# A change to a kernel

A Trainium2 kernel in raw Bass. Each change is traced through the code before it is run; then its result is given, and at the end why.

## The inputs

From the reference program:

~~~python
D_MODEL = 1024
BATCH = 1
SEQ = 128
DEPTH = 1
DEC_BATCH = 1
DEC_SEQ = 512
PAST_LEN = 128
GRID_W = 64
CONV_WIDTH = D_MODEL // 2
DN_HEADS = 4
DN_DK = (D_MODEL // 2) // DN_HEADS
DN_DV = (D_MODEL // 2) // DN_HEADS
DN_KEY = DN_HEADS * DN_DK
DN_VAL = DN_HEADS * DN_DV
CHUNK = 64
D_FF = 2816
N_MOD = 9
EPS = 1e-6
PROJ_DIM = 3 * CONV_WIDTH + 2 * DN_KEY + 2 * DN_VAL + 4 * DN_HEADS
SPLITS = [CONV_WIDTH, 2 * CONV_WIDTH, 3 * CONV_WIDTH,
          3 * CONV_WIDTH + 2 * DN_KEY + DN_VAL,
          3 * CONV_WIDTH + 2 * DN_KEY + 2 * DN_VAL]
kernel_name = "hybrid_conv_gdn_macaron_diffusion_step"
_drawn_inputs = setup_inputs
def setup_inputs(seed: int = 0) -> dict:
    key = jax.random.key(seed)
    ks = jax.random.split(key, 24)
    nrm = lambda k, shape, s: jax.random.normal(k, shape, jnp.float32) * s
    gain = lambda k, shape: 1.0 + 0.02 * jax.random.normal(k, shape, jnp.float32)
    dt = jnp.exp(jax.random.uniform(ks[15], (DEPTH, 2, DN_HEADS), jnp.float32,
                                    np.log(1e-3), np.log(1e-1)))
    return {
        "x_prompt": nrm(ks[0], (BATCH, SEQ, D_MODEL), 1.0),
        "x_sample": nrm(ks[1], (DEC_BATCH, DEC_SEQ, D_MODEL), 1.0),
        "state_dn_fwd": nrm(ks[2], (DEC_BATCH, DEPTH, DN_HEADS, DN_DK, DN_DV), 1.0),
        "state_dn_bwd": nrm(ks[3], (DEC_BATCH, DEPTH, DN_HEADS, DN_DK, DN_DV), 1.0),
        "c": nrm(ks[4], (DEC_BATCH, D_MODEL), 1.0),
        "c_ctx": nrm(ks[5], (D_MODEL,), 1.0),
        "w_ada": nrm(ks[6], (DEPTH, D_MODEL, N_MOD * D_MODEL), 0.5 * D_MODEL ** -0.5),
        "b_ada": nrm(ks[7], (DEPTH, N_MOD * D_MODEL), 0.02),
        "norm_ffn1": gain(ks[8], (DEPTH, D_MODEL)),
        "w_ffn1_in": nrm(ks[9], (DEPTH, D_MODEL, 2 * D_FF), D_MODEL ** -0.5),
        "w_ffn1_out": nrm(ks[10], (DEPTH, D_FF, D_MODEL), D_FF ** -0.5),
        "norm_mix": gain(ks[11], (DEPTH, D_MODEL)),
        "w_mix_in": nrm(ks[12], (DEPTH, D_MODEL, PROJ_DIM), D_MODEL ** -0.5),
        "conv_w": nrm(ks[13], (DEPTH, 3, CONV_WIDTH), 3 ** -0.5),
        "dn_conv_w": nrm(ks[14], (DEPTH, 3, 2 * DN_KEY + DN_VAL), 3 ** -0.5),
        "dn_a_log": jnp.log(jax.random.uniform(ks[16], (DEPTH, 2, DN_HEADS), jnp.float32, 1.0, 16.0)),
        "dn_dt_bias": dt + jnp.log(-jnp.expm1(-dt)),
        "dn_norm": gain(ks[17], (DEPTH, DN_DV)),
        "w_mix_out": nrm(ks[18], (DEPTH, CONV_WIDTH + DN_VAL, D_MODEL), (CONV_WIDTH + DN_VAL) ** -0.5),
        "norm_ffn2": gain(ks[19], (DEPTH, D_MODEL)),
        "w_ffn2_in": nrm(ks[20], (DEPTH, D_MODEL, 2 * D_FF), D_MODEL ** -0.5),
        "w_ffn2_out": nrm(ks[21], (DEPTH, D_FF, D_MODEL), D_FF ** -0.5),
        "norm_final": gain(ks[22], (D_MODEL,)),
    }
def setup_inputs(seed=0):
    import zlib
    import numpy as np
    out = dict(_drawn_inputs(seed))
    spreads = {}
    factors = {'state_dn_bwd': 2.887,
     'norm_ffn1': 8.0,
     'dn_norm': 64.0,
     'norm_ffn2': 21.738,
     'norm_final': 7.935}
    for name, (base, spread) in spreads.items():
        noise = np.random.default_rng([zlib.crc32(name.encode()), seed]).standard_normal(out[name].shape)
        drawn = base * np.exp(spread * noise) if base else spread * noise
        out[name] = __import__('jax').numpy.asarray(drawn.astype(out[name].dtype))
    for name, factor in factors.items():
        out[name] = (out[name] * factor).astype(out[name].dtype)
    return out
~~~

## The kernel

This version passes the check below. Parts that the changes do not touch are left out, as marked.

~~~python
from contextlib import ExitStack
import numpy as np
import concourse.bass as bass
from concourse import mybir
F32 = mybir.dt.float32
F32R = mybir.dt.float32r
BF16 = mybir.dt.bfloat16
ALU = mybir.AluOpType
ACT = mybir.ActivationFunctionType
P = 128
D = 1024
KD = D // P
# ... lines 13 to 24 left out
HEADS = 4
# ... lines 26 to 30 left out
BS = 16
# ... lines 32 to 34 left out
GROUPS_DN = 2 * NC
HPL = BPC * (BS * P + BS)
PREP0 = 11
# ... lines 38 to 43 left out
U_MI = U_F1O + 3 * KD
U_MO = U_MI + 28
# ... lines 46 to 51 left out
A_MI = A_F1O + KD
A_MO = A_MI + 28
# ... lines 54 to 62 left out
NCONST = C_ROW + 8
# ... lines 64 to 84 left out
def hybrid_layer(nc, x_prompt, x_sample, state_f, state_b, c, c_ctx, w_ada, b_ada, norm1, w1i, w1o, norm_mix,
# ... lines 86 to 88 left out
    with ctx:
        sem = lambda name: ctx.enter_context(nc.semaphore(name))
        place = {"at": 16512}
        def sb(name, shape, dt, at=None):
            size = int(np.prod(shape[1:])) * (2 if dt == BF16 else 4)
            if at is None:
                at = place["at"]
                place["at"] += (size + 31) // 32 * 32
            return nc.alloc_sbuf_tensor_at(name, shape, dt, offset=at)
        x = sb("x", [P, KD, T], F32)
        at_h = place["at"]
        h_hi = sb("h_hi", [P, KD, T + 2], F32R)
        h_lo = sb("h_lo", [P, KD, T + 2], F32R)
        at_g = place["at"]
# ... lines 103 to 119 left out
        ident = sb("ident", [P, P], F32)
# ... lines 121 to 139 left out
        B = 4 * T
# ... lines 141 to 160 left out
        Xm = sb("Xm", [P, HEADS, P], F32, at=at_g + 36 * B + 2048)
# ... lines 162 to 166 left out
        rows = sb("rows", [P, 8], F32, at=off)
# ... lines 168 to 173 left out
        spots = [at_g + 24 * B + 2048 * i for i in range(10)]
        per = lambda name: [sb(f"{name}{d}", [P, HEADS, P], F32, at=spots.pop(0)) for d in range(2)]
        DT = per("DT")
        Erow, LTp, QKp, qgp = per("Erow"), per("LTp"), per("QKp"), per("qgp")
        spots = [at_g + 20 * B + 2048 * i for i in range(2)]
        kep = per("kep")
        sub = {name: sb("sub_" + name, [P, BS, BS], F32, at=at_g + 32 * B + 1024 * i)
               for i, name in enumerate(("u", "n", "x", "xt", "tmp", "mask"))}
        x_of = (sub["x"], sub["x"], sb("sub_x2", [P, BS, BS], F32, at=at_ssq))
# ... lines 183 to 195 stand in the diff
        keep = lambda name, n: nc.dram_tensor(name, [NC, 2, n], F32).ap()
        d_lt = nc.dram_tensor("d_lt", [(NC + 1) // 2, 2 * HEADS * HPL], F32).ap()
        d_qk, d_qg, d_ke = keep("d_qk", P * CW), keep("d_qg", P * CW), keep("d_ke", P * CW)
        d_sel = nc.dram_tensor("d_sel", [(NC + 1) // 2, 2 * 4 * P * HEADS * BS], F32).ap()
# ... lines 200 to 204 left out
        w3_hi = sb("w3_hi", [P, KD * P], F32R, at=at_h + 6 * 4 * (T + 2) + 16)
        w3_lo = sb("w3_lo", [P, KD * P], F32R, at=at_h + 4 * (KD + 6) * (T + 2) + 16)
# ... lines 207 to 241 left out
        ps = [ctx.enter_context(nc.psum_tensor(f"ps{i}", [P, 512], F32)) for i in range(8)]
# ... lines 243 to 251 left out
        in_wab, in_tri, in_lev = in_x[0:3]
        WAB_IN, TRI_IN, LEV_IN, S_IN = 16 + 16, 16 + 80, 16 + 48, 16 + 16
# ... lines 254 to 256 left out
        hi_ready, lo_ready, mm_done = sem("hi_ready"), sem("lo_ready"), sem("mm_done")
# ... lines 258 to 282 left out
        cc_rdy, u_rdy, uc_rdy, y_rdy, z_rdy = (sem(n) for n in ("cc_rdy", "u_rdy", "uc_rdy", "y_rdy", "z_rdy"))
        wab_h, wab_rdy, ab_mm, ab_ev = (sem(n) for n in (
            "wab_h", "wab_rdy", "ab_mm", "ab_ev"))
        tok_tr, tok_evA, tok_evB = sem("tok_tr"), sem("tok_evA"), sem("tok_evB")
# ... lines 287 to 290 left out
        x_mm, xm_rdy, tr_mm, tt_mm, t_rdy, lev_rdy = (sem(n) for n in (
            "x_mm", "xm_rdy", "tr_mm", "tt_mm", "t_rdy", "lev_rdy"))
        t0_rdy, r0_rdy = (lambda n: (lev_rdy, 7 * n + 1)), (lambda n: (lev_rdy, 7 * n + 3))
        q_rdy, nt_rdy = (lambda n, i: (lev_rdy, 7 * n + 4 + i)), (lambda n, m: (lev_rdy, 7 * n + (2, 6, 7)[m]))
        re_rdy, rc_rdy, eq_rdy, e_rdy, wa_rdy, wc_rdy, ls_rdy = (sem(n) for n in (
# ... lines 296 to 303 left out
        xg_rdy, y_tr, y_ev, y_fin, out_done = (sem(n) for n in (
            "xg_rdy", "y_tr", "y_ev", "y_fin", "out_done"))
# ... lines 306 to 336 left out
        def _(sp):
# ... lines 338 to 385 left out
            def load_pair(f, s, q, cols):
                for b in range(2):
                    dst = raw_of(f, s, q)[:, b, :].rearrange("p (k f) -> p k f", k=KD)
# ... lines 389 to 418 left out
            def pack(b):
# ... lines 420 to 423 left out
                for d in range(2):
                    for odd in range(2):
                        p0 = 64 * d + m * odd
# ... lines 427 to 543 left out
            for t in range(NC):
                sp.wait_ge(*((y_fin, 1), (y_ev, KD + 1), (y_fin, 2), (y_ev, KD + 3), (y_fin, 3))[t])
                dst = y_prompt[0] if t == 0 else y_sample[0, (t - 1) * P:t * P, :]
# ... lines 547 to 549 left out
        def _(pe):
# ... lines 551 to 566 left out
            def acc_wait(a_half, slot):
                if not (isinstance(a_half, int) and a_half == 0):
                    pe.wait_ge(acc_free[slot], a_half)
# ... lines 570 to 635 left out
            def first_pair():
# ... lines 637 to 658 left out
                for s in range(2):
# ... lines 660 to 666 left out
                    last.then_inc(mm_done, 1)
            def swiglu_in(i, u0, a0, after=(lambda: None, lambda: None)):
                for b in range(2):
                    acc_wait(a0 // 2 + i, b)
# ... lines 671 to 676 left out
            for s in range(3):
                for half in range(2):
                    one, two = ada_steps(s, half)
# ... lines 680 to 695 left out
            def seven(f, s, q):
                X, Y, Z, W = xyzw[q]
# ... lines 698 to 700 left out
                if early:
                    acc_wait(A_OUT[f] // 2 - 2 + (1 if first else 2), 0)
# ... lines 703 to 709 left out
                if early:
                    acc_wait(A_OUT[f] // 2 - 2 + (1 if first else 2), 1)
# ... lines 712 to 744 left out
            def swiglu_out(u0, a0, g0, g_hi, g_lo, before=lambda j: None, after=lambda j: None, upto=KD):
                for j in range(upto):
                    s = j % 2
                    before(j)
                    acc_wait(a0 // 2 + j // 2, s)
# ... lines 750 to 754 left out
            hs = lambda t, h: t[:, h * P:h * P + P]
# ... lines 756 to 800 left out
            def tokens(t):
                if t == 0:
                    pe.wait_ge(qs_rdy, 12)
                    for d in range(2):
                        pe.wait_ge(dt_rdy[d], NC)
                for isv in range(2):
                    if t > 0:
                        pe.wait_ge((tok_evA, tok_evB)[isv], t)
                    for h in range(HEADS):
                        last = pe.transpose(ps[5 if isv else 4 if t < 2 else 1][:, h * P:h * P + P],
                                            qkv[:, (8 if isv else 4) + h, t * P:t * P + P], ident[:, :])
                    last.then_inc(tok_tr, 1)
            bank = [[ps[4 * d + i] for i in range(4)] for d in range(2)]
            x_bank, u_bank, t_bank = ps[3], ps[7], ps[0]
            def level_x(n, m):
                pe.wait_ge(*nt_rdy(n, m))
                if m == 0:
                    pe.wait_ge(*t0_rdy(n))
                else:
                    pe.wait_ge(t_rdy, 2 * n + m)
# ... lines 821 to 829 stand in the diff
            acc_wait(A_MI // 2, 1)
            unit(U_MI + 1, 1, KD, h_hi, h_lo, 1)
            spread(1)
            for n in range(2, 28):
                if n == 2:
                    unit(U_MI + n, 0, KD, h_hi, h_lo, 2)
                else:
                    acc_wait(A_MI // 2 + n // 2, n % 2)
# ... lines 838 to 844 stand in the diff
                        i = HEADS * t + n - 3
                        last = pe.matmul(ps[4][:, i:i + 1], ss[:, n - 3, t * P:t * P + P], ones[:, :], start=True, stop=True)
                    last.then_inc(ssm, 1)
                if n == 7:
                    pe.wait_ge(wab_rdy, 1)
                    pe.wait_ge(ss_rdy, 1)
                    for k in range(KD):
                        for i, m in enumerate((h_hi, h_lo)):
# ... lines 853 to 871 left out
                if 0 <= g + 1 < GROUPS_DN:
                    row(*divmod(g + 1, 2))
                if n == 25:
                    tokens(0)
                if n == 26:
                    tokens(1)
                    for d in range(2):
# ... lines 879 to 903 stand in the diff
                if n == 1:
                    pe.wait_ge(in_s[d], S_IN)
                for h in range(HEADS):
                    last = pe.matmul(hs(bank[d][1], h), ke[d][:, h, :], s_in[:, h, :], start=True, stop=True)
                last.then_inc(w_mm[d], 1)
            def v_product(n, d):
                pe.wait_ge(wa_rdy, 2 * n + d + 1)
                pe.wait_ge(wc_rdy, 2 * n + d + 1)
# ... lines 912 to 917 left out
            def s_product(n, d):
                pe.wait_ge(vn_rdy[d], n + 1)
                pe.wait_ge(kg_rdy[d], n + 1)
                for h in range(HEADS):
                    last = pe.matmul(hs(bank[d][1], h), kg[d][:, h, :], VN[d][:, h, :], start=True, stop=True)
                last.then_inc(s_mm[d], 1)
            def o_product(n, d, half):
                s_in = s_of(n, d)
                pe.wait_ge(vn_rdy[d], n + 1)
                pe.wait_ge(in_qk[d], 16 * (2 * n + 1))
                if n > 0:
                    pe.wait_ge(o_read[d], n - d)
                for h in range(2 * half, 2 * half + 2):
                    if n == 0:
                        last = pe.matmul(hs(bank[0][2], h), VN[d][:, h, :], QK[d][:, h, :], start=d == 0 and h == 0, stop=d == 1,
                                         skip_group_check=True)
                    else:
                        last = pe.matmul(hs(bank[d][2], h), VN[d][:, h, :], QK[d][:, h, :], start=True, stop=False)
                    if n > 0:
                        last = pe.matmul(hs(bank[d][2], h), s_in[:, h, :], qg[d][:, h, :], start=False, stop=True)
                if half == 1:
                    last.then_inc(o_mm[d], 1)
            def o_squares(i):
                pe.wait_ge(oq_rdy, HEADS + i + 1)
                if i == 0:
                    pe.wait_ge(wa_rdy, 2 * NC)
# ... lines 944 to 960 left out
            for n in range(-1, NC):
                nx, more = n + 1, n < NC - 1
# ... lines 963 to 968 left out
                if n == NC - 1:
                    o_squares(0)
                    for d in range(2):
# ... lines 972 to 990 stand in the diff
                        w_product(nx, 0, s_of(nx, 0))
                    else:
                        tokens(3)
                    turn_r(nx, 1)
                    if n >= 0:
                        w_product(nx, 1, s_of(nx, 1))
                    else:
                        tokens(4)
                    level_x(nx, 2)
# ... lines 1000 to 1006 left out
            def pair_tile(k, wait=None, units=(0, 1)):
# ... lines 1008 to 1010 left out
                for s in units:
# ... lines 1012 to 1016 left out
                    if k == KD - 1:
                        last.then_inc(mm_done, 1)
            def mix_out(j):
                s = 2 if j == 2 else j % 2
                pe.wait_ge(lo_ready, U_MO + j + 1)
# ... lines 1022 to 1028 left out
                last.then_inc(mm_done, 1)
            o_squares(2)
            pe.wait_ge(lo_ready, U_MO + 2)
# ... lines 1032 to 1046 left out
            for j in range(2, KD):
                if j > 2:
                    acc_wait(A_MO // 2 + j // 2, j % 2)
                mix_out(j)
            acc_wait(A_F2I // 2, 0)
            unit(U_F2I, 0, KD, h_hi, h_lo, 0, h_wait=lambda k: (h_rdy, 2 * KD + k + 1))
            sum_squares(2)
            acc_wait(A_F2I // 2, 1)
            unit(U_F2I + 1, 1, KD, h_hi, h_lo, 1, between=lambda k: spread(2) if k == 3 else None)
            unit(U_F2I + 2, 0, KD, h_hi, h_lo, 2)
            acc_wait(A_F2I // 2 + 1, 1)
# ... lines 1058 to 1071 left out
            def part(u, slot, to, t0, t1, k0, k1, start, stop):
# ... lines 1073 to 1078 left out
                last.then_inc(mm_done, 1)
# ... lines 1080 to 1085 left out
            acc_wait(A_F2O // 2 + 3, 1)
# ... lines 1087 to 1089 left out
            acc_wait(A_F2O // 2 + 4, 0)
# ... lines 1091 to 1101 left out
        def _(act):
            def split_hi(u, slot, kt, u_half, first=False):
                act.wait_ge(w_in[slot], 16 * u_half + 16)
                if not first:
                    act.wait_ge(mm_done, u - 1)
                nc.scalar.activation(w_hi[:, slot, 0:kt * P], w_raw[:, slot, 0:kt * P], ACT.Copy
                                     ).then_inc(hi_ready, 1)
            act.dma_start(ident[:, :], consts[:, C_ID:C_ID + P]).then_inc(in_id, 16)
# ... lines 1110 to 1124 left out
            nc.scalar.activation(vec[:, :], ps[0][:, 0:NROWS], ACT.Copy).then_inc(vec_rdy, 1)
            nc.scalar.activation(bada[:, :], ps[0][:, P:P + 9 * KD], ACT.Copy).then_inc(vec_rdy, 1)
            act.wait_ge(misc_set, 5)
            act.wait_ge(sq_rdy, NC)
            nc.scalar.activation(rms[:, :], rms[:, :], ACT.Sqrt, bias=eps[:, :], scale=1.0 / D).then_inc(rt_rdy, 1)
# ... lines 1130 to 1138 left out
            def ada_out(n, width):
# ... lines 1140 to 1142 left out
                nc.scalar.activation(ada_r[:, 0:width], adap[:, 0:width], ACT.Copy).then_inc(ada_row, 1)
# ... lines 1144 to 1147 left out
            def spread_out(m):
                act.wait_ge(sum_mm, 2 * m + 1)
                nc.scalar.activation(rinv[:, 0:4 * P], ps[4][:, :], ACT.Copy)
                nc.scalar.activation(rinv[:, 4 * P:T], ps[5][:, 0:P], ACT.Copy).then_inc(r_rdy, 1)
            def gained_hi(m, k):
                act.wait_ge(gain_rdy, 1 + k // 4 if m == 0 else 4)
                for i, t0, t1 in GROUPS:
                    last = nc.scalar.activation(h_hi[:, k, t0:t1], x[:, k, t0:t1], ACT.Identity,
                                                scale=gain[:, m, k, i:i + 1])
# ... lines 1157 to 1181 left out
            def normed(f, k):
                act.wait_ge(*n_rdy(f, k))
                for i, t0, t1 in GROUPS:
                    last = nc.scalar.activation(hf[:, k, t0:t1], xn[k % 2][:, t0:t1], ACT.Identity,
                                                scale=gain[:, 2 * f, k, i:i + 1], bias=mod[:, 6 * KD * f + k, i:i + 1])
                last.then_inc(vhi, 1)
            def part_hi(f, i, v, src):
                if i < 4:
                    act.wait_ge(*tsum(f, i))
                nc.scalar.activation(v[0][:, :, :], src, ACT.Copy).then_inc(vhi, 1)
# ... lines 1192 to 1204 left out
            def operand_hi(s, p, w, src):
                nc.scalar.activation(w[0][:, :], src, ACT.Copy).then_inc(oh_rdy, 1)
# ... lines 1207 to 1222 left out
            def seven(f, s, q, prep=True, before_c11=lambda: None):
                X, Y, Z, W = xyzw[q]
# ... lines 1225 to 1231 left out
                nc.scalar.activation(p1, X, ACT.Copy).then_inc(act_ev, 1)
                hi_last(f, s, q, ((mm_done, U_OUT[f]),) * 2 if first else ((pr_done, 7 * s - 1), (pr_done, 7 * s)))
                if first:
                    part_hi(f, 5, B21, hf[:, 4:KD, 0:TH])
                    part_hi(f, 6, B22, hf[:, 4:KD, TH:T])
                    for i in range(2):
                        act.wait_ge(*tl_rdy(f, 4))
                        nc.scalar.activation(B11[i][:, :, :], b11_g[i][:, :, :].bitcast(F32), ACT.Copy).then_inc(vhi, 1)
# ... lines 1240 to 1247 left out
            def halve_hi(f, k):
# ... lines 1249 to 1253 left out
                nc.scalar.activation(g2_hi[:, k, :], g32[:, k, :], ACT.Copy).then_inc(gh_rdy, 1)
# ... lines 1255 to 1312 left out
            flat = lambda t: t[:, :, :].rearrange("p h j -> p (h j)")
# ... lines 1314 to 1317 left out
            def tok(t):
                act.wait_ge(tok_tr, 2 * t + 1)
                if t == 0:
                    act.wait_ge(st_lt, 16 * NC)
                    for d in range(2):
                        act.wait_ge(st_qk[d], 16 * (3 * NC - 2))
                nc.scalar.activation(ktok[:, t, :], ps[4 if t < 2 else 1][:, :], ACT.Copy).then_inc(tok_evA, 1)
            def x_out(n, m):
# ... lines 1326 to 1332 stand in the diff
                return last
            for n in range(28):
                evicted = (acc_free[n % 2], A_MI // 2 + n // 2 + 1)
                if n == 4:
                    act.wait_ge(in_wab, WAB_IN)
                    nc.scalar.activation(wab_2[:, :, 0, :], wab[:, :, :], ACT.Copy).then_inc(wab_h, 1)
# ... lines 1339 to 1347 left out
                if n == PREP0:
                    act.wait_ge(dve_g, 2)
                    nc.scalar.activation(gsm["gl"][:, :, :, :], gsm["gt"][:, :, :, :], ACT.Exp)
                    nc.scalar.activation(gsm["kgs"][:, :, :, :], gsm["t2"][:, :, :, :], ACT.Exp).then_inc(act_g, 1)
                if n == 26:
                    tok(0)
# ... lines 1354 to 1359 stand in the diff
                    act.wait_ge(row_rdy[d], m + 1)
                    if m > 1:
                        act.wait_ge(qg_rdy[d], m - 1)
                    nc.scalar.activation(flat(Erow[d]), ps[4 + d][:, :], ACT.Exp).then_inc(erow_rdy[d], 1)
                g -= 1
                if 0 <= g < GROUPS_DN:
# ... lines 1366 to 1379 left out
                if n < CONV0:
# ... lines 1381 to 1384 left out
                    biased(cc, ACT.Identity).then_inc(pb_rdy, 1)
# ... lines 1386 to 1388 left out
                    nc.scalar.activation(cv[:, :], cc[:, :], ACT.Identity, scale=tap).then_inc(cv_rdy, 1)
# ... lines 1390 to 1394 left out
                elif n >= Z_0:
# ... lines 1396 to 1399 left out
                    nc.scalar.activation(zs[:, k, :], zs[:, k, :], ACT.Copy, scale=vec[:, R_DNN:R_DNN + 1]
                                         ).then_inc(z_rdy, 1)
                elif n % 3 == 0:
                    act.wait_ge(*evicted)
                    if n == CONV0:
                        act.wait_ge(uc_rdy, 12)
# ... lines 1406 to 1428 stand in the diff
                    "p (h j) -> p h j", h=HEADS), ACT.Copy).then_inc(o_read[d], 1)
            def first_state(d):
                act.wait_ge(s_mm[d], 1)
                nc.scalar.activation(flat(Sb[d]), ps[4 * d + 1][:, :], ACT.Copy).then_inc(s_rdy[d], 1)
# ... lines 1433 to 1437 left out
            act.wait_ge(in_lev, LEV_IN)
            for n in range(-1, NC):
                nx = n + 1
# ... lines 1441 to 1451 stand in the diff
                        tok(3)
                    if n > 0 and o_first(n, 0):
                        o_out(n, 0)
                    if n == 3:
                        split_hi(U_MO, 0, KD, U_MO // 2)
                    t_out(nx, 1)
                    if n < 0:
                        tok(4)
                    w_out(nx)
                    x_out(nx, 2)
# ... lines 1462 to 1472 left out
                if n in (1, 2):
                    act.wait_ge(y_rdy, 4)
                    for k in (2 * n - 2, 2 * n - 1):
                        nc.scalar.activation(yc_hi[:, k, :], yc[:, k, :], ACT.Copy).then_inc(yh_rdy, 1)
# ... lines 1477 to 1488 left out
            act.wait_ge(w_in[0], 16 * ((U_MO + 2) // 2) + 16)
            nc.scalar.activation(w3_hi[:, :], w_raw[:, 0, :], ACT.Copy).then_inc(hi_ready, 1)
# ... lines 1491 to 1524 left out
            def scale_x(j, t0=0, t1=T):
                if j > 1:
                    act.wait_ge(y_tr, j - 1)
                nc.scalar.activation(xg[:, j % 2, t0:t1], x[:, j, t0:t1], ACT.Identity,
                                     scale=vec[:, R_NF + j:R_NF + j + 1]).then_inc(xg_rdy, 1)
            def copy_y(j):
                act.wait_ge(y_tr, j + 1)
                nc.scalar.activation(yo[:, 0:4, j * P:j * P + P], ps[6][:, :].rearrange("p (t f) -> p t f", t=4), ACT.Copy)
                nc.scalar.activation(yo[:, 4, j * P:j * P + P], ps[7][:, 0:P], ACT.Copy).then_inc(y_ev, 1)
            def copy_last(i, t0, t1, bank):
                act.wait_ge(y_tr, KD + i)
                nc.scalar.activation(yo[:, t0:t1, P * (KD - 1):], bank[:, 0:(t1 - t0) * P].rearrange(
                    "p (t f) -> p t f", t=t1 - t0), ACT.Copy).then_inc(y_ev, 1)
# ... lines 1538 to 1541 left out
            def scale_row(i, t):
                act.wait_ge(r_rdy, 7 + i)
                act.wait_ge(y_ev, KD + 2 * i)
                nc.scalar.activation(yo[:, t, :], yo[:, t, :], ACT.Copy, scale=rfin[:, t:t + 1]).then_inc(y_ev, 1)
# ... lines 1546 to 1570 left out
        def _(dve):
# ... lines 1572 to 1662 left out
            def gate_first(f, i):
                dve.wait_ge(acc_free[1], A_IN[f] // 2 + i + 1)
                dve.wait_ge(sa_rdy, i + (SA0[f] + 1))
                dst = g32[:, i, :] if isinstance(i, int) else g32[:, bass.ds(i, 1), :].rearrange("p a t -> p (a t)")
# ... lines 1667 to 1701 left out
            def gate_pair(f, s):
# ... lines 1703 to 1706 left out
                dst = g32[:, i, :] if isinstance(i, int) else g32[:, bass.ds(i, 1), :].rearrange("p a t -> p (a t)")
                nc.vector.tensor_tensor(dst, sa[:, 0:T], pn[:, 0:T], ALU.mult).then_inc(gp_rdy, 1)
            def seven(f, s, q, prep=True, before_c21=lambda: None):
                X, Y, Z, W = xyzw[q]
# ... lines 1711 to 1832 left out
            def residual(m, j, done, a_slot, n):
                dve.wait_ge(mm_done, done)
# ... lines 1835 to 1874 left out
            def gates_first():
# ... lines 1876 to 1886 left out
                for d in range(2):
                    nc.vector.tensor_scalar(G["t3"][:, d], ab4[:, 2 * d + 1], -1.0, None, ALU.mult).then_inc(ab_ev, 1)
# ... lines 1889 to 1912 left out
            def prepare(i, d):
# ... lines 1914 to 1926 left out
                nc.vector.tensor_tensor(flat(QKp[d]), ps[7][:, :], flat(DT[d]), ALU.mult).then_inc(qk_rdy[d], 1)
                if d == 1 and i % 2 == 0:
                    for e in range(2):
                        dve.wait_ge(lt_rdy[e], i + 1)
                    if i == 0:
                        nc.vector.tensor_tensor(flat(LTp[1]), flat(LTp[1]), flat(LTp[0]), ALU.add).then_inc(ls_rdy, 1)
                    else:
                        for e in range(2):
                            nc.vector.tensor_tensor(flat(LTp[e]), flat(LTp[e]), flat(LTp[3 - e]), ALU.add).then_inc(ls_rdy, 1)
            def sub_start(b):
# ... lines 1937 to 1945 left out
                nc.vector.tensor_tensor(neg[half:P, :, :], u[half:P, :, :].rearrange("p a b -> p b a"),
                                        mask[half:P, :, :], ALU.mult).then_inc(u_read, 1)
                link(nc.vector.tensor_scalar(xs[:, :, :], mask[:, :, :], 0.0, None, ALU.max))
            def sub_rows(j1, j0, b=0):
                neg, xs, tmp = sub["n"], x_of[b], sub["tmp"]
                for j in range(j1, j0 - 1, -1):
                    w = BS - 1 - j
                    link(nc.vector.tensor_tensor(
                        tmp[:, 0:w, 0:w], neg[:, j:j + 1, j + 1:BS].to_broadcast([P, w, w]),
                        xs[:, j + 1:BS, j + 1:BS].rearrange("p k i -> p i k"), ALU.mult))
                    link(nc.vector.tensor_reduce(xs[:, j, j + 1:BS], tmp[:, 0:w, 0:w], mybir.AxisListType.X, ALU.add))
# ... lines 1957 to 1961 left out
            def tok(t):
                dve.wait_ge(tok_tr, 2 * t + 2)
                if t == 0:
                    dve.wait_ge(st_lt, 16 * NC)
                    for d in range(2):
# ... lines 1967 to 1972 stand in the diff
                    nc.vector.tensor_tensor(wab_2[:, :, 1, :], wab[:, :, :], wab_2[:, :, 0, :].bitcast(F32), ALU.subtract
                                            ).then_inc(wab_rdy, 1)
                if n == 6:
                    dve.wait_ge(in_tri, TRI_IN)
                    nc.vector.tensor_copy(negb[:, :, :], negf[:, :, :])
                    link(nc.vector.tensor_copy(identb[:, :], ident[:, :]))
                if n == 9:
                    gates_first()
                if 0 <= n - PREP0 - 2 < GROUPS_DN:
                    prepare(*divmod(n - PREP0 - 2, 2))
# ... lines 1983 to 1993 left out
                if 9 <= n <= PREP0:
                    for t in range(2 * (n - 9), min(2 * (n - 9) + 2, NC)):
                        kt = qkv[:, 4:8, t * P:t * P + P]
                        dve.wait_ge(k_mm, t + 1)
                        nc.vector.tensor_tensor(kt, kt, ps[4 + t % 2][:, :].rearrange("p (h j) -> p h j", h=HEADS), ALU.mult
                                                ).then_inc(qn_rdy, 1)
                if n == 26:
                    tok(0)
                    sub_rows(3, 0)
                    sub_end()
# ... lines 2004 to 2010 stand in the diff
                elif n <= 12:
                    dve.wait_ge(pb_rdy, n)
                elif n > Z_0:
                    dve.wait_ge(z_rdy, 2 * (n - Z_0 - 1) + 1)
                elif n % 3 == 0:
                    dve.wait_ge(y_rdy, (n - CONV0) // 3)
                elif n % 3 == 1:
# ... lines 2018 to 2043 left out
                elif n % 3 == 2:
                    m = (n - CONV0) // 3
                    dve.wait_ge(acc_free[n % 2], A_MI // 2 + n // 2 + 1)
                    shifted(yc[:, m, :], cv).then_inc(y_rdy, 1)
# ... lines 2048 to 2060 left out
                if n == 24:
                    sub_start(1)
                    sub_rows(BS - 2, 9)
                if n == 25:
                    sub_rows(8, 4)
# ... lines 2066 to 2068 left out
            def o_add(i):
                c0 = ODONE[i]
                dve.wait_ge(osq_rdy, i + 1)
                if i == 0:
# ... lines 2073 to 2093 stand in the diff
                for d in range(2):
# ... lines 2095 to 2101 stand in the diff
                if n == 0:
                    dve.wait_ge(act_g, 5)
                beta4 = G["beta"][:, d, chunk(n, d), :].rearrange("p (h a) -> p h a", a=1).to_broadcast([P, HEADS, P])
                nc.vector.tensor_tensor(VN[d][:, :, :], b3(bank[d][1]), beta4, ALU.mult).then_inc(vn_rdy[d], 1)
# ... lines 2106 to 2120 left out
            def o_out(n, d):
                c0 = chunk(n, d)
                dve.wait_ge(o_mm[d], n + 1)
                dst = ot[:, :, c0 * P:c0 * P + P]
                dve.wait_ge(o_read[1 - d], NC - c0 if d == 0 else c0 + 1)
                nc.vector.tensor_tensor(dst, dst, b3(bank[d][2]), ALU.add).then_inc(o_read[d], 1)
            dve.wait_ge(in_lev, LEV_IN)
            for n in range(-1, NC):
                nx, more = n + 1, n < NC - 1
                if n >= 0:
                    for d in range(2):
                        new_v(n, d)
                if n == NC - 1:
# ... lines 2134 to 2144 stand in the diff
                    update(nx, 1)
                    if n == 3:
                        split_lo(U_MO, 0, KD)
                    if n < 0:
                        tok(3)
                        sub_rows(6, 6, 2)
                    else:
                        for d in range(2):
                            v_less(nx, d)
# ... lines 2154 to 2179 left out
            def o_scale(i):
# ... lines 2181 to 2185 left out
                nc.vector.tensor_tensor(oc, oc, b3(ps[4 + i % 3]), ALU.mult).then_inc(on_rdy, 1)
# ... lines 2187 to 2195 left out
            dve.wait_ge(hi_ready, U_MO + 3)
# ... lines 2197 to 2244 left out
            def residual_part(bank, pieces, done):
                dve.wait_ge(mm_done, done)
# ... lines 2247 to 2254 left out
            def scale_row(i, t):
                dve.wait_ge(r_rdy, 7 + i)
                dve.wait_ge(y_ev, KD + 2 * i)
                nc.vector.tensor_scalar(yo[:, t, :], yo[:, t, :], rfin[:, t:t + 1], None, ALU.mult).then_inc(y_fin, 1)
# ... lines 2259 to 2274 left out
        def _(pool):
# ... lines 2276 to 2289 left out
            pool.wait_ge(in_lev, LEV_IN)
# ... lines 2291 to 2295 left out
            def mask(n, m):
# ... lines 2297 to 2301 left out
                nc.gpsimd.tensor_tensor(NT[i % 2][:, :, :], LT[:, :, :], rep(lev[:, m, :]), ALU.mult).then_inc(lev_rdy, 1)
            def keys(n):
                if n == 0:
# ... lines 2305 to 2307 left out
                    pool.wait_ge(y_rdy, 4)
# ... lines 2309 to 2314 left out
            for n in range(NC):
# ... lines 2316 to 2320 left out
                expand(Tc0, n, 0).then_inc(lev_rdy, 1)
                mask(n, 0)
                if n > 0:
# ... lines 2324 to 2331 stand in the diff
                expand(Re[0], n, 2).then_inc(lev_rdy, 1)
                if n > 0:
                    pool.wait_ge(tr_mm, 3 * n - 1)
                    pool.wait_ge(e_rdy, 2 * n)
                expand(Rc[0], n, 3).then_inc(lev_rdy, 1)
# ... lines 2337 to 2346 left out
            for i in range(EARLY):
                oc = ot[:, :, ODONE[i] * P:ODONE[i] * P + P]
                pool.wait_ge(osq_rdy, i + 1)
                nc.gpsimd.tensor_tensor(oc, oc, zs[:, :, ODONE[i] * P:ODONE[i] * P + P], ALU.mult).then_inc(oz_rdy, 1)
# ... lines 2351 to 2354 left out
def kernel(**inputs):
# ... lines 2356 to 2359 left out
    for name in _INS:
        a = np.ascontiguousarray(inputs[name])
        arrays[f"in_{name}"] = a
        args.append(nc.dram_tensor(f"in_{name}", a.shape, mybir.dt.from_np(a.dtype), kind="ExternalInput").ap())
    arrays["in_consts"] = constants()
    args.append(nc.dram_tensor("in_consts", (P, NCONST), F32, kind="ExternalInput").ap())
    for i, shape in enumerate(_OUTS):
        args.append(nc.dram_tensor(f"out_{i}", shape, F32, kind="ExternalOutput").ap())
# ... lines 2368 to 2370 left out
~~~

## The check

Each version is built for the chip and then run in the instruction-level simulator with its race detector on. The run must end, and the outputs must be finite and agree with the reference within bounds. A version can fail by a data race, a semaphore race, a deadlock, NaN or inf, wrong values, a read of memory that it has not written, or a refusal by the build. The simulator fills memory that was never written with NaN and refuses most reads of bytes that still belong to an earlier tile.

## Change 1, to the kernel above

~~~diff
--- before.py
+++ after.py
@@ -183,13 +183,19 @@
         early = [at_g + 32 * B + 6144, at_g + 32 * B + 8192, at_g + 36 * B + 6144, at_g + 36 * B + 8192]
         Tc0, NTa, LT, Rc0 = (sb(n, [P, HEADS, P], F32, at=at) for n, at in zip(("Tc0", "NTa", "LT", "Rc0"), early))
         LTp += [sb(f"LTk{d}", [P, HEADS, P], F32, at=early[d]) for d in range(2)]
-        spots = [at_h + 2048 * i for i in range(20)] + [at_g + 40 * B + 2048 * i for i in range(5)] + \
-                [at_g + 8 * B + 2048 * i for i in range(5)]
+        spots = [at_g + 40 * B + 2048 * i for i in range(4)] + [at_h + 2048 * i for i in range(20)] + \
+                [at_g + 40 * B + 8192] + [at_g + 8 * B + 2048 * i for i in range(5)]
         one = lambda name: sb(name, [P, HEADS, P], F32, at=spots.pop(0))
         NT = [NTa, one("NTb")]
         Tm = one("Tm")
-        Re = [one("Re1"), one("Re2")]
-        Rc = [one("Rc1"), one("Rc2")]
+        Re, Rc = [one("Re1")], [one("Rc1")]
+        Re.append(one("Re2"))
+        Rc.append(one("Rc2"))
+        Re20, Rc20 = (sb(f"R{i}20", [P, HEADS, P], F32, at=at_g + 22 * B + 2048 * i) for i in range(2))
+        def re_of(n, m):
+            return Re20 if n == 0 and m == 1 else Re[m]
+        def rc_of(n, m):
+            return Rc20 if n == 0 and m == 1 else Rc[m]
         W = per("W")
         QK, qg, ke = (per(n) for n in ("QK", "qg", "ke"))
         kg, VN, VD, Sa, Sb, Sc = (per(n) for n in ("kg", "VN", "VD", "Sa", "Sb", "Sc"))
@@ -821,9 +827,33 @@
                 if n > 0 or m > 0:
                     pe.wait_ge(xm_rdy, 3 * n + m)
                 for h in range(HEADS):
-                    last = pe.matmul(hs(ps[6] if n == 0 and m == 0 else x_bank, h), NT[(3 * n + m) % 2][:, h, :], (Tm if m else Tc0)[:, h, :],
+                    last = pe.matmul(hs(ps[6] if n == 0 and m < 2 else x_bank, h), NT[(3 * n + m) % 2][:, h, :], (Tm if m else Tc0)[:, h, :],
                                      start=True, stop=True)
                 last.then_inc(x_mm, 1)
+            def level_tr(n, m):
+                pe.wait_ge(xm_rdy, 3 * n + m + 1)
+                if m == 0:
+                    pe.wait_ge(*r0_rdy(n))
+                    if n > 0:
+                        pe.wait_ge(wa_rdy, 2 * n)
+                else:
+                    pe.wait_ge(rc_rdy, 2 * n + m)
+                for h in range(HEADS):
+                    last = pe.matmul(hs(u_bank, h), Xm[:, h, :], (rc_of(n, m - 1) if m else Rc0)[:, h, :], start=True, stop=True)
+                last.then_inc(tr_mm, 1)
+            def turn_r(n, m):
+                pe.wait_ge(re_rdy, 2 * n + m + 1)
+                if n > 0 or m > 0:
+                    pe.wait_ge(t_rdy, 2 * n + m)
+                for h in range(HEADS):
+                    last = pe.transpose(hs(t_bank, h), re_of(n, m)[:, h, :], ident[:, :])
+                last.then_inc(tt_mm, 1)
+            def first_levels(k):
+                if k == 2:
+                    level_tr(0, 0)
+                if k == 5:
+                    acc_wait(A_MO // 2, 0)
+                    turn_r(0, 0)
             acc_wait(A_MI // 2, 0)
             unit(U_MI, 0, KD, h_hi, h_lo, 0, h_wait=lambda k: (h_rdy, KD + k + 1))
             sum_squares(1)
@@ -838,7 +868,8 @@
                     unit(U_MI + n, n % 2, KD, h_hi, h_lo, n % 2,
                          between=(lambda k: gate_sums() if k == 1 else None) if n == PREP0 else
                          (lambda k: products((n - PREP0 - 2) // 2) if k == 1 else None)
-                         if n in range(PREP0 + 4, PREP0 + 2 + GROUPS_DN, 2) else lambda k: None)
+                         if n in range(PREP0 + 4, PREP0 + 2 + GROUPS_DN, 2) else
+                         first_levels if n == 27 else lambda k: None)
                 if 3 <= n <= 6:
                     pe.wait_ge(q2_rdy, n - 2)
                     for t in range(NC):
@@ -879,25 +910,7 @@
                         pe.wait_ge(lt_rdy[d], NC)
                         pe.wait_ge(qk_rdy[d], NC)
                     level_x(0, 0)
-            acc_wait(A_MO // 2, 0)
-            def level_tr(n, m):
-                pe.wait_ge(xm_rdy, 3 * n + m + 1)
-                if m == 0:
-                    pe.wait_ge(*r0_rdy(n))
-                    if n > 0:
-                        pe.wait_ge(wa_rdy, 2 * n)
-                else:
-                    pe.wait_ge(rc_rdy, 2 * n + m)
-                for h in range(HEADS):
-                    last = pe.matmul(hs(u_bank, h), Xm[:, h, :], (Rc0, Rc[0], Rc[1])[m][:, h, :], start=True, stop=True)
-                last.then_inc(tr_mm, 1)
-            def turn_r(n, m):
-                pe.wait_ge(re_rdy, 2 * n + m + 1)
-                if n > 0 or m > 0:
-                    pe.wait_ge(t_rdy, 2 * n + m)
-                for h in range(HEADS):
-                    last = pe.transpose(hs(t_bank, h), Re[m][:, h, :], ident[:, :])
-                last.then_inc(tt_mm, 1)
+            level_x(0, 1)
             def w_product(n, d, s_in):
                 pe.wait_ge(in_ke[d], 16 * n)
                 pe.wait_ge(s_rdy[d], n)
@@ -972,19 +985,17 @@
                         for half in range(2):
                             o_product(n, d, half)
                     o_squares(1)
+                if n < 0:
+                    tokens(2)
+                    acc_wait(A_MO // 2, 1)
+                elif more:
+                    level_tr(nx, 0)
+                    s_product(n, 0)
+                    turn_r(nx, 0)
+                    s_product(n, 1)
+                    level_x(nx, 1)
+                    o_product(n, 0, 0)
                 if more:
-                    level_tr(nx, 0)
-                    if n >= 0:
-                        s_product(n, 0)
-                    turn_r(nx, 0)
-                    if n >= 0:
-                        s_product(n, 1)
-                    else:
-                        tokens(2)
-                        acc_wait(A_MO // 2, 1)
-                    level_x(nx, 1)
-                    if n >= 0:
-                        o_product(n, 0, 0)
                     level_tr(nx, 1)
                     if n >= 0:
                         o_product(n, 0, 1)
@@ -1326,7 +1337,17 @@
                 act.wait_ge(x_mm, 3 * n + m + 1)
                 if n > 0 or m > 0:
                     act.wait_ge(tr_mm, 3 * n + m)
-                nc.scalar.activation(flat(Xm), ps[6 if n == 0 and m == 0 else 3][:, :], ACT.Copy).then_inc(xm_rdy, 1)
+                nc.scalar.activation(flat(Xm), ps[6 if n == 0 and m < 2 else 3][:, :], ACT.Copy).then_inc(xm_rdy, 1)
+            def t_out(n, m):
+                act.wait_ge(tt_mm, 2 * n + m + 1)
+                nc.scalar.activation(flat(Tm), ps[0][:, :], ACT.Copy).then_inc(t_rdy, 1)
+            def rows_on(n):
+                act.wait_ge(re_rdy, 2 * n + 1)
+                if n > 0:
+                    act.wait_ge(wa_rdy, 2 * n)
+                    act.wait_ge(tr_mm, 3 * n)
+                for i, dst in ((2, re_of(n, 1)), (3, rc_of(n, 1))):
+                    nc.scalar.activation(flat(dst), flat(Re[0]), ACT.Identity, scale=rows[:, i:i + 1]).then_inc(eq_rdy, 1)
             def biased(dst, func):
                 for g, t0, t1 in GROUPS:
                     last = nc.scalar.activation(dst[:, t0:t1], pn[:, t0:t1], func, bias=pn[:, T + g:T + g + 1])
@@ -1354,6 +1375,11 @@
                 if n == 27:
                     tok(1)
                     x_out(0, 0)
+                    t_out(0, 0)
+                    act.wait_ge(y_rdy, 4)
+                    rows_on(0)
+                    x_out(0, 1)
+                    tok(2)
                 g = n - PREP0 - 1
                 if 2 <= g < GROUPS_DN:
                     m, d = divmod(g, 2)
@@ -1406,23 +1432,13 @@
                     else:
                         act.wait_ge(u_rdy, (n - CONV0) // 3)
                     biased(cc, ACT.Identity).then_inc(cc_rdy, 1)
-            def t_out(n, m):
-                act.wait_ge(tt_mm, 2 * n + m + 1)
-                nc.scalar.activation(flat(Tm), ps[0][:, :], ACT.Copy).then_inc(t_rdy, 1)
-            def rows_on(n):
-                act.wait_ge(re_rdy, 2 * n + 1)
-                if n > 0:
-                    act.wait_ge(wa_rdy, 2 * n)
-                    act.wait_ge(tr_mm, 3 * n)
-                for i, dst in ((2, Re[1]), (3, Rc[1])):
-                    nc.scalar.activation(flat(dst), flat(Re[0]), ACT.Identity, scale=rows[:, i:i + 1]).then_inc(eq_rdy, 1)
             def w_out(n):
                 act.wait_ge(rc_rdy, 2 * n + 2)
                 for d in range(2):
                     p0 = 64 * (1 - d)
                     if n > 0:
                         act.wait_ge(v_mm[d], n)
-                    nc.scalar.activation(flat(W[d])[p0:p0 + 64], flat(Rc[1])[p0:p0 + 64], ACT.Copy).then_inc(wc_rdy, 1)
+                    nc.scalar.activation(flat(W[d])[p0:p0 + 64], flat(rc_of(n, 1))[p0:p0 + 64], ACT.Copy).then_inc(wc_rdy, 1)
             def o_out(n, d):
                 act.wait_ge(o_mm[1 if n == 0 else d], n + 1)
                 nc.scalar.activation(ot[:, :, chunk(n, d) * P:chunk(n, d) * P + P], ps[4 * d + 2][:, :].rearrange(
@@ -1441,11 +1457,10 @@
                 if n < NC - 1:
                     if n == 0:
                         first_state(0)
-                    t_out(nx, 0)
-                    rows_on(nx)
-                    if n < 0:
-                        tok(2)
-                    x_out(nx, 1)
+                    if n >= 0:
+                        t_out(nx, 0)
+                        rows_on(nx)
+                        x_out(nx, 1)
                     if n == 0:
                         first_state(1)
                     if n < 0:
@@ -1967,6 +1982,21 @@
                         dve.wait_ge(st_qk[d], 16 * (3 * NC - 2))
                 nc.vector.tensor_copy(vtok[:, t, :], ps[5][:, :]).then_inc(tok_evB, 1)
             flat = lambda t: t[:, :, :].rearrange("p h j -> p (h j)")
+            def update(n, m):
+                dve.wait_ge(tr_mm, 3 * n + m + 1)
+                for i, (dst, rdy) in enumerate(((re_of(n, m), re_rdy), (rc_of(n, m), rc_rdy))):
+                    if m == 0:
+                        dve.wait_ge(*q_rdy(n, i))
+                    else:
+                        dve.wait_ge(e_rdy, 2 * n + i + 1)
+                    nc.vector.scalar_tensor_tensor(out=flat(dst), in0=ps[7][:, :], scalar=rows[:, 2 * m + i:2 * m + i + 1],
+                                                   in1=flat(dst), op0=ALU.mult, op1=ALU.add).then_inc(rdy, 1)
+            def rows_add(n):
+                dve.wait_ge(rc_rdy, 2 * n + 1)
+                for i, dst in enumerate((re_of(n, 1), rc_of(n, 1))):
+                    dve.wait_ge(eq_rdy, 2 * n + i + 1)
+                    nc.vector.scalar_tensor_tensor(out=flat(dst), in0=flat(Rc[0]), scalar=rows[:, 3 - i:4 - i],
+                                                   in1=flat(dst), op0=ALU.mult, op1=ALU.add).then_inc(e_rdy, 1)
             for n in range(28):
                 if n == 4:
                     dve.wait_ge(wab_h, 1)
@@ -2004,7 +2034,11 @@
                 if n == 27:
                     tok(1)
                     sub_start(2)
-                    sub_rows(BS - 2, 8, 2)
+                    sub_rows(BS - 2, 11, 2)
+                    dve.wait_ge(in_lev, LEV_IN)
+                    update(0, 0)
+                    sub_rows(10, 8, 2)
+                    rows_add(0)
                 dve.wait_ge(mm_done, U_MI + n + 1)
                 if n == 0:
                     dve.wait_ge(r_rdy, 4)
@@ -2073,21 +2107,6 @@
                     dve.wait_ge(oq_rdy, HEADS)
                 nc.vector.tensor_tensor(osq[i % 3][:, :, :], osq[i % 3][:, :, :], qkv[:, 0:4, c0 * P:c0 * P + P], ALU.add
                                         ).then_inc(oq_rdy, 1)
-            def update(n, m):
-                dve.wait_ge(tr_mm, 3 * n + m + 1)
-                for i, (dst, rdy) in enumerate(((Re[m], re_rdy), (Rc[m], rc_rdy))):
-                    if m == 0:
-                        dve.wait_ge(*q_rdy(n, i))
-                    else:
-                        dve.wait_ge(e_rdy, 2 * n + i + 1)
-                    nc.vector.scalar_tensor_tensor(out=flat(dst), in0=ps[7][:, :], scalar=rows[:, 2 * m + i:2 * m + i + 1],
-                                                   in1=flat(dst), op0=ALU.mult, op1=ALU.add).then_inc(rdy, 1)
-            def rows_add(n):
-                dve.wait_ge(rc_rdy, 2 * n + 1)
-                for i, dst in enumerate((Re[1], Rc[1])):
-                    dve.wait_ge(eq_rdy, 2 * n + i + 1)
-                    nc.vector.scalar_tensor_tensor(out=flat(dst), in0=flat(Rc[0]), scalar=rows[:, 3 - i:4 - i],
-                                                   in1=flat(dst), op0=ALU.mult, op1=ALU.add).then_inc(e_rdy, 1)
             def w_add(n):
                 dve.wait_ge(tr_mm, 3 * n + 3)
                 dve.wait_ge(re_rdy, 2 * n + 2)
@@ -2095,7 +2114,7 @@
                     p0 = 64 * d
                     if n > 0:
                         dve.wait_ge(v_mm[d], n)
-                    nc.vector.tensor_tensor(flat(W[d])[p0:p0 + 64], flat(Re[1])[p0:p0 + 64], ps[7][p0:p0 + 64, :], ALU.add
+                    nc.vector.tensor_tensor(flat(W[d])[p0:p0 + 64], flat(re_of(n, 1))[p0:p0 + 64], ps[7][p0:p0 + 64, :], ALU.add
                                             ).then_inc(wa_rdy, 1)
             def new_v(n, d):
                 dve.wait_ge(v_mm[d], n + 1)
@@ -2134,11 +2153,13 @@
                     o_add(1)
                     split_lo(U_MO + 1, 1, KD)
                 if more:
-                    update(nx, 0)
+                    if n >= 0:
+                        update(nx, 0)
                     if n > 0:
                         for d in range(2):
                             new_state(n, d)
-                    rows_add(nx)
+                    if n >= 0:
+                        rows_add(nx)
                     if n < 0:
                         tok(2)
                         sub_rows(7, 7, 2)
@@ -2324,8 +2345,7 @@
                     pool.wait_ge(tr_mm, 3 * n - 2)
                 expand(Rc0, n, 1).then_inc(lev_rdy, 1)
                 if n == 0:
-                    pool.wait_ge(mm_done, U_MO)
-                    pool.wait_ge(tok_tr, 1)
+                    pool.wait_ge(y_rdy, 4)
                 if n > 0:
                     pool.wait_ge(tt_mm, 2 * n - 1)
                     pool.wait_ge(eq_rdy, 2 * n)
~~~

### Trace

1. Hunks in order.
   - Allocation: `spots` now starts with four tiles at `at_g + 40 * B`. `Re20`/`Rc20` are added at `at_g + 22 * B`, with `re_of`/`rc_of`.
   - PE: `level_x(0,1)` moves to `ps[6]`. `level_tr`/`turn_r` are defined earlier, and `first_levels` runs them inside unit 27. `acc_wait(A_MO // 2, 0)` moves there, `level_x(0,1)` follows the loop, and the n = -1 branch is reordered.
   - Act: `x_out` reads `ps[6]` for m < 2. At n = 27, `t_out`, `rows_on`, `x_out(0,1)` and `tok(2)` are added.
   - DVE: `update(0,0)` and `rows_add(0)` move into n = 27, with an `in_lev` wait.
   - Pool: `mm_done`/`tok_tr` waits give way to `y_rdy` 4.

2. Addresses. T = 640 from five blocks of 128, so B = 2560. NTb, Tm, Re1 and Rc1 take 40B+0, 2048, 4096 and 6144. Re2 and Rc2 take at_h+0 and +2048, and W takes +4096 and +6144. Then come QK at slots 4-5, qg 6-7, ke 8-9, kg 10-11, VN 12-13, VD 14-15, Sa 16-17 and Sb 18-19. Sc keeps 40B+8192 and 8B. The count is still 30 and no two names coincide. Re20/Rc20 span 22B to 22B+4096, which ends before DT at 24B = 22B+5120. kep ends at 20B+4096, below 22B. No overlap appears among the printed names.

3. Does anything early write over `h_hi`/`h_lo` while unit 27 reads them? Early writes go to Re1, Rc1, NTb, Tm, Re20 and Rc20, all outside at_h. Re2/Rc2 are in at_h, but `re_of(0,1)` and `rc_of(0,1)` divert n = 0 to Re20/Rc20, so their first write is `rows_on(1)`. W is written after `rc_rdy` 2 or `tr_mm` 3. Both descend from `level_tr(0,1)`, issued after unit 27; the Trainium skill states that matmuls complete in program order. W is therefore safe.

4. kg is the remaining at_h question, because Pool loses `pool.wait_ge(mm_done, U_MO)`. `keys(0)` has its own n == 0 block with `pool.wait_ge(y_rdy, 4)` and three omitted lines. Whether those lines contain an `mm_done` wait, and where `keys` is called, is not printed. The SP loads of QK, qg and ke also have omitted waits. Nothing printed shows a collision, but this risk remains.

5. Is the 40B area free when Pool expands into Re1? The new `y_rdy` 4 wait is met by `shifted(yc[:, 3, :], cv)` at n = 23, the end of the convolution. Tm is written by Act in `t_out(0,0)` before Act's own `y_rdy` wait. It waits `tt_mm` 1, after `re_rdy` 1, after `lev_rdy` 4, which Pool increments after `y_rdy` 4. That chain carries the order. For Re20, Act waits for `y_rdy` 4 directly. The earlier occupants' declarations are omitted.

6. Can the new cross-engine waits lock?
   - After unit 25 and `tokens(0)`, PE runs unit 26, `tokens(1)` and `level_x(0,0)`, giving `x_mm` 1. Act at n = 27 runs `x_out(0,0)`, giving `xm_rdy` 1.
   - PE at k = 2 runs `level_tr(0,0)` after `lev_rdy` 3, giving `tr_mm` 1. DVE runs `update(0,0)` before its `mm_done` wait, giving `re_rdy` 1 and `rc_rdy` 1.
   - PE at k = 5 waits for the acc_free[0] eviction of unit 26, already behind Act and DVE, then gives `tt_mm` 1.
   - Act's `t_out` gives `t_rdy` 1 and `rows_on` gives `eq_rdy` 1, 2. DVE's `rows_add` gives `e_rdy` 1, 2.
   - After unit 27, `level_x(0,1)` needs `lev_rdy` 6, `t_rdy` 1 and `xm_rdy` 1, giving `x_mm` 2.
   - Act's `x_out(0,1)` gives `xm_rdy` 2. PE's `tokens(2)` needs no slot 1 eviction and gives `tok_tr` 5 for Act's `tok(2)`.
   Only then is `acc_wait(A_MO // 2, 1)` reached, with DVE free to evict unit 27. No cycle appears.

7. Unit 27 itself needs split weights. Where the loops issue its `split_hi`/`split_lo` is omitted. `split_hi` waits on `mm_done` only to `u - 1`, which permits it two units early. A split placed after Act's new block would lock, but no printed line places it there.

8. PSUM banks. `ps[7]` was last read by `prepare`; the PE waits for `qk_rdy[d]` NC before `level_x(0,0)` close it. `ps[0]` is slot 0, guarded by the acc_wait at k = 5. `ps[6]` is rewritten only after `xm_rdy` 1, the end of Act's read. `tokens(2)` uses `ps[1]`, another slot 0 bank, already free. `level_x(0,2)` uses `ps[3]` after `acc_wait(A_MO // 2, 1)`. Unit 27 accumulates elsewhere, so groups started between its matmuls do not clear its bits: the Trainium skill's PSUM page limits the clear to the output's own bank and quadrants.

9. Is `rows` ready? DVE now waits for `in_lev` before `update(0,0)`. Act reads `rows` in `rows_on(0)` before its own `in_lev` wait, but after `re_rdy` 1, which DVE gives after that wait. The dependency is transitive and complete.

10. Values and readers. `level_tr(n,1)` reads `rc_of(n,0)` = Rc[0], and `level_tr(0,2)` reads Rc20. `turn_r(0,1)` reads Re20. `rows_add`, `update(0,1)`, `w_add` and `w_out` use the same helpers. Increment counts per level are unchanged: re_rdy 2n+m+1, tr_mm 3n+m+1. `sub_rows` splits 14..8 into 14..11 and 10..8 with no row lost.

11. For n ≥ 0 the PE order level_tr, s_product, turn_r, s_product, level_x, o_product is the old one. Act and DVE guards skip exactly the n = -1 work that moved, so nothing is issued twice. Tokens keep t = 0..4 order; `tok_evB` 2 comes from DVE `tok(1)`.

12. The riskiest printed access is Pool's early write to Re1 at 40B+4096, closed by `pool.wait_ge(y_rdy, 4)`. Act's Re20 write has the same closure. The kg write stays partly unseen. The forecast is a pass, with a data race over at_h or an older tile as the chief alternative.

Verdict before the run: it passes the check (chance of passing: 69 in 100).

### Result

The version failed with a data race.

~~~text
RaceCondition: Single-core race (core 0)
WRITE(w3_lo_166) without proper synchronization with prior op READ(Sb0_161) that updates out_done to 16, but this WRITE only waited on out_done >= 0. The prior op is SDMA packets on HWDGE queue of Activation (qActDynamicHW) engines 0,1,2,3,4,5,6,7,8,9,10,11,12,13,14,15 (#11 on engine 0).
Prior Instruction I-9659 : ACT DMACopy wait:S[s_rdy0]>=1 out=[dt.float32@out_2_set:[[128, 128], [16384, 4], [1, 128]]] in=[dt.float32@Sb0_161_set:[[512, 128], [128, 4], [1, 128]]] queue=qActDynamicHW mode=Copy oob_is_err=True cce_op=AluOpType.bypass single_packet=False ant_dge_precooked=True  update:S[out_done]+=16
Current Instruction I-12034 : DVE TensorTensor wait:S[hi_ready]>=75 out=[dt.float32r@w3_lo_166_set:[[1024, 128], [1, 1024]]] in=[dt.float32@w_raw_52_set:[[2048, 128], [1, 1024]], dt.float32@w3_hi_165_set:[[1024, 128], [1, 1024]]] op=AluOpType.subtract  update:S[lo_ready]++1
~~~

## Trying a fix

The message puts DVE's write of `w3_lo` (I-12034, `hi_ready` 75) against Activation's DMA that reads `Sb0` into `out_2` and raises `out_done` to 16. The new `spots` line sets this off. Eight tiles from `kg` to `Sa` now end at slot 17, so `Sb` moves from 40B+4096 to `at_h` slots 18 and 19, bytes 36864 to 40960. `w3_lo` starts at 4·14·642+16 = 35968 and ends at 40064, so it meets both `Sb` tiles. `hi_ready` says nothing about the DMAs' completion. DVE must wait for both state stores; 32 likely counts them, since `Sb1`'s DMA is left out. Waiting here also covers later writers ordered after `w3_lo`; moving `Sb` would give up a placement or meet unseen occupants.

~~~diff
--- before.py
+++ after.py
@@ -2215,4 +2215,5 @@
                 last = nc.vector.tensor_tensor(oc, oc, zs[:, :, c0 * P:c0 * P + P], ALU.mult)
             link(last)
+            dve.wait_ge(out_done, 32)
             dve.wait_ge(hi_ready, U_MO + 3)
             nc.vector.tensor_tensor(w3_lo[:, :], w_raw[:, 0, :], w3_hi[:, :].bitcast(F32), ALU.subtract
~~~

With the full count of 32, both reads of `Sb` have ended before DVE overwrites their bytes, and rewrites of `h_lo` ordered after `w3_lo` inherit that. Increments for the y outputs come after `y_fin`, hence after this wait. The risks are that the unseen `Sb1` store does not supply the second 16, which would deadlock, and that a later reuse of a moved tile holds another race. Both weigh less than the evidence for the patch. Chance of passing: 80 in 100.

The patched version passed the check.

The run confirms that `out_done` reaches 32 and that this wait closes the race; the patched version was not run on a chip. It cures the fault. That `Sb1`'s store supplies the second 16 is a guess at left-out lines. "DVE must wait" is too strong: the `spots` line is another place to mend. Not all y stores wait on `y_fin` themselves: two wait on `(y_ev, KD + 1)` and `(y_ev, KD + 3)`, but SP issues them behind its wait for `y_fin` 1.

## Why change 1 failed

The deciding rule is that a write over bytes which a DMA reads must be ordered after that DMA. The Trainium skill's DMA page adds that only the full semaphore increment shows a DMA to be done. Before the change VD held slots 18 and 19, and Sb lay outside `w3_lo`.

A chip is exposed too: a late copy could send weight bytes to the output. How often it would was not measured.

The trace in hindsight. Step 2 went wrong. It listed "VD 14-15, Sa 16-17 and Sb 18-19" correctly, then closed with "No overlap appears among the printed names". It had compared the spots only with one another and with a few `at_g` tiles. `w3_hi` and `w3_lo` have printed offsets in the same at_h area, and `nc.scalar.activation(w3_hi[:, :], w_raw[:, 0, :], ACT.Copy)` shows that `w3_hi` is written after the level loop. Computing the range of `w3_lo` and asking which tiles now lie there gives Sb where VD used to be, and the second Sa tile, at slot 17, where the second VN tile used to be. `first_state` shows Sb being filled early, so the next question was what still reads it when `w3_lo` is written.

Step 3 looked only at writes that come too early over `h_hi`/`h_lo`, not at later tenants of those bytes. Step 4's "Nothing printed shows a collision" overlooks the same printed offsets: `w3_lo` shares bytes with the second Sa tile, and `w3_hi` with slots 7 to 9, the second qg tile and both ke tiles. The run reported no race there, but those bytes had to be checked. Step 12 named a race over at_h only as an alternative, and of the at_h tiles it singled out kg. Step 7 is also loose: `act.wait_ge(mm_done, u - 1)` lets a split run while unit u - 1 is unfinished, one unit ahead, not two.

The patched version keeps every tile where the change put it and adds the missing wait.

To carry over. When a list of fixed offsets is reordered, compute the byte range of every other tile with an explicit offset in that area. For each tile that changes place, check that its first write is ordered after the earlier tenant's last access, and that its own last access, an output DMA included, is ordered before the later tenant writes.
